# A change to a kernel

A Trainium2 kernel in raw Bass. Each change is traced through the code before it is run; then its result is given, and at the end why.

## The inputs

From the reference program:

~~~python
D_MODEL = 1024
BATCH = 1
SEQ = 256
DEPTH = 1
D_POOL = D_MODEL
POOL_GROUPS = 4
POOL_GROUP_DIM = D_POOL // POOL_GROUPS
POOL_WINDOWS = (2, 4, 8, 16)
D_MLSTM = D_MODEL
MLSTM_HEADS = 4
HEAD_DIM = D_MLSTM // MLSTM_HEADS
N_DIRS = 2
CONV_WIDTH = 5
CHUNK = 128
N_BRANCHES = 2
EPS = 1e-6
NEG_INIT = -1e30
SPLIT_SIZES = (D_POOL, D_POOL, D_MLSTM, D_MLSTM, D_MLSTM, D_MLSTM, D_MLSTM,
               2 * N_DIRS * MLSTM_HEADS, D_MODEL, D_MODEL)
D_IN = 2 * D_POOL + 5 * D_MLSTM + 2 * N_DIRS * MLSTM_HEADS + N_BRANCHES * D_MODEL
DEPTH_2 = 2
NORM_EPS = 1e-6
ROPE_THETA = 10000.0
Q_BLOCK = 128
A_HEADS = 8
A_HEAD_DIM = 64
IDX_HEADS = 8
IDX_DIM = 64
DSA_TOPK_MAX = 256
B_HEADS = 8
B_HEAD_DIM = 64
MOBA_BLOCK = 256
MOBA_TOPK = 3
MOBA_Q_CHUNK = 16
EVEN_IN_COLS = int(sum(EVEN_COLS))
EVEN_SPLITS = tuple(int(c) for c in np.cumsum(EVEN_COLS)[:-1])
EVEN_OUT_COLS = A_HEADS * A_HEAD_DIM + B_HEADS * B_HEAD_DIM
C_HEADS = 16
C_NOPE = 64
C_ROPE = 32
C_V = 64
def setup_inputs(seed=0):
    out = dict(first_inputs(seed))
    for name, value in second_inputs(seed + 1).items():
        if name != "x":
            out[name + "_2"] = value
    return out
def setup_inputs(seed=0):
    import zlib
    import numpy as np
    out = dict(_drawn_inputs(seed))
    spreads = {}
    factors = {'conv_qk_b': 6.537,
     'b_igate': 8.0,
     'attn_norm_2': 3.763,
     'ffn_norm_2': 8.0,
     'final_norm_2': 2.863,
     'mla_q_norm_2': 8.0,
     'mla_kv_norm_2': 8.0,
     'peer_w_q_2': 3.795,
     'peer_sub_keys_2': 3.802,
     'peer_u_2': 4.185,
     'peer_v_2': 3.783}
    for name, (base, spread) in spreads.items():
        noise = np.random.default_rng([zlib.crc32(name.encode()), seed]).standard_normal(out[name].shape)
        drawn = base * np.exp(spread * noise) if base else spread * noise
        out[name] = __import__('jax').numpy.asarray(drawn.astype(out[name].dtype))
    for name, factor in factors.items():
        out[name] = (out[name] * factor).astype(out[name].dtype)
    return out
~~~

## The kernel

This version passes the check below. Parts that the changes do not touch are left out, as marked.

~~~python
from contextlib import ExitStack
import numpy as np
import concourse.bass as bass
from concourse import mybir
F32 = mybir.dt.float32
F32R = mybir.dt.float32r
F16 = mybir.dt.float16
I32 = mybir.dt.int32
U32 = mybir.dt.uint32
ALU = mybir.AluOpType
ACT = mybir.ActivationFunctionType
AX = mybir.AxisListType
P = 128
S = 256
NT = S // P
D = 1024
KT = D // P
# ... lines 18 to 26 left out
F_ROWS = slice(64, 64 + ROWS)
GATES = F_ROWS.stop
CHUNK = 512
SECTIONS = ("q", "k", "u_a", "z_a", "o", "z_b", "g_a", "g_b")
SEC = {n: i for i, n in enumerate(SECTIONS)}
NSEC = len(SECTIONS)
# ... lines 33 to 39 left out
EV_COLS = EV_IW + IH
# ... lines 41 to 43 left out
MLA_COLS = MLA_CHUNKS * MLA_CHUNK
PH, NKEYS, PK = 8, 128, 16
TILE = MLA_COLS
SLOTS = 4
# ... lines 48 to 61 left out
ARENA = 37312
# ... lines 63 to 65 left out
TILES = ([("w_proj_pool", j, D) for j in range(KT)]
# ... lines 67 to 79 left out
FIRST = {}
for _m, _item in enumerate(TILES):
    FIRST.setdefault(_item[0], _m)
def build(nc, ins, out):
    with ExitStack() as ctx:
        def fixed(name, shape, dt=F32):
            start = -(-nc.sbuf_base // 32) * 32
            return ctx.enter_context(nc.sbuf_tensor(name, shape, dt)), start
        def sem(name):
            return ctx.enter_context(nc.semaphore(name))
        def rounded(name, shape, at):
            return nc.alloc_sbuf_tensor_at(name, shape, F32R, offset=at)
        BUF = SLOTS * TILE * 4
        x, x_at = fixed("x_tok", [P, NT, D])
        _, h_at = fixed("h_T", [P, KT, S])
        _, other_at = fixed("h_other", [P, KT, S])
        wbuf, wbuf_at = fixed("wbuf", [P, NW, SLOTS * TILE])
        vectors, _ = fixed("vec", [P, NVEC["vec"]])
        cst, _ = fixed("cst", [P, NCST])
        trig, _ = fixed("trig", [P, NT, 2, 48])
        _, arena_at = fixed("arena", [P, ARENA])
        def carver():
            at = arena_at
            def carve(name, shape, dt=F32, stack=None):
                nonlocal at
                start = at
                at = start + -(-int(np.prod(shape[1:])) * (2 if dt is F16 else 4) // 32) * 32
                assert at <= arena_at + 4 * ARENA, name
                return nc.alloc_sbuf_tensor_at(name, shape, dt, offset=start)
            carve.at = lambda: at
            return carve
        g = {
            "carver": carver, "rounded": rounded, "sem": sem,
            "bank": ctx.enter_context(nc.psum_tensor("bank", [P, 8, 512], F32)),
            "x": x, "wbuf": wbuf,
            "ring": wbuf[:, 0, :].rearrange("p (j c) -> p j c", c=TILE),
            "tile_hi": rounded("tile_hi", [P, SLOTS, TILE], wbuf_at + BUF),
# ... lines 117 to 122 stand in the diff
            "vec_loaded": sem("vec_loaded"), "cst_loaded": sem("cst_loaded"), "x_loaded": sem("x_loaded"),
            "in_loaded": [sem(f"in_loaded{b}") for b in range(2)],
            "ring_loaded": [sem(f"ring_loaded{j}") for j in range(SLOTS)],
            "hi_done": sem("hi_done"), "lo_done": sem("lo_done"), "used": sem("used"),
        }
        early = []
        def early_sem(name):
            early.append(sem(name))
            return early[-1]
        def late_sem(name):
            return free.pop() if free else sem(name)
        g["early"], g["early_sem"], g["late_sem"] = early, early_sem, late_sem
# ... lines 135 to 140 left out
        last = last_norm(nc, g, ins, out)
        layers = (first, even, expert0, mla, expert1, last)
        with nc.Block() as block:
            @block.sync
            def _(sp):
# ... lines 146 to 148 left out
            def _(pe):
# ... lines 150 to 152 left out
            def _(act):
# ... lines 154 to 156 left out
            def _(dve):
# ... lines 158 to 168 left out
def load_tile(sp, g, ins, m):
    if m < len(TILES):
        name, j, width = TILES[m]
        if m >= SLOTS:
            sp.wait_ge(g["lo_done"], m - SLOTS + 1)
# ... lines 174 to 178 left out
def round_tile(nc, act, g, m):
    if m < len(TILES):
        slot, width = m % SLOTS, TILES[m][2]
        act.wait_ge(g["ring_loaded"][slot], DMA * (m // SLOTS + 1))
        if m >= SLOTS:
            act.wait_ge(g["used"], m - SLOTS + 1)
        nc.scalar.activation(g["tile_hi"][:, slot, 0:width], g["ring"][:, slot, 0:width], ACT.Copy).then_inc(g["hi_done"], 1)
def rest_tile(nc, dve, g, m):
    if m < len(TILES):
        slot, width = m % SLOTS, TILES[m][2]
        dve.wait_ge(g["hi_done"], m + 1)
        nc.vector.tensor_tensor(g["tile_lo"][:, slot, 0:width], g["ring"][:, slot, 0:width],
                                g["tile_hi"][:, slot, 0:width].bitcast(F32), ALU.subtract).then_inc(g["lo_done"], 1)
def columns_product(nc, pe, g, m, out, hi, lo, ready=None):
    pe.wait_ge(g["lo_done"], m + 1)
    for k in range(KT):
        if ready is not None:
            ready(k)
        last = three_products(nc, out, g["tile_hi"][:, m % SLOTS, :], g["tile_lo"][:, m % SLOTS, :], hi[:, k, :], lo[:, k, :],
                              k, k == 0, k == KT - 1)
    last.then_inc(g["used"], 1)
def rows_product(nc, pe, g, m, sums, operands, chunks, half=None):
    slot = m % SLOTS
    pe.wait_ge(g["lo_done"], m + 1)
    for i, (hi, lo, start, stop) in enumerate(operands):
        for c, cols in enumerate(chunks[i]):
            for t in range(NT):
                last = three_products(nc, sums(c, t, cols), hi, lo, g["tile_hi"][:, slot, cols], g["tile_lo"][:, slot, cols],
# ... lines 207 to 209 left out
    last.then_inc(g["used"], 1)
def turn_columns(nc, g, pe, source, k, bank_at, turned):
    for t in range(NT):
        last = nc.tensor.transpose(g["bank"][:, bank_at, t * P:(t + 1) * P], source(t, k), const(g, "ident"))
    last.then_inc(turned, 1)
def turned_hi(nc, g, act, dst, k, bank_at, gain, turned, done):
    act.wait_ge(turned, k + 1)
    nc.scalar.activation(dst[:, k, :], g["bank"][:, bank_at, 0:S], ACT.Copy, scale=gain(k)).then_inc(done, 1)
def turned_lo(nc, g, dve, dst, hi, k, bank_at, gain, hi_done, done):
    dve.wait_ge(hi_done, k + 1)
    nc.vector.scalar_tensor_tensor(out=dst[:, k, :], in0=g["bank"][:, bank_at, 0:S], scalar=gain(k),
                                   in1=hi[:, k, :].bitcast(F32), op0=ALU.mult, op1=ALU.subtract).then_inc(done, 1)
def inverse_root(nc, dve, step, quarter, half_root, out):
# ... lines 223 to 226 left out
    nc.vector.tensor_tensor(out, out, half_root, ALU.add).then_inc(step, 1)
    dve.wait_ge(step, 3)
    nc.vector.reciprocal(out, out).then_inc(step, 1)
    dve.wait_ge(step, 4)
def three_products(nc, out, hi, lo, other_hi, other_lo, k, start, stop, **kw):
    cols = slice(k * P, (k + 1) * P)
# ... lines 233 to 238 stand in the diff
    with ExitStack() as own:
        proj_at = sb.at()
        proj = sb("proj", [P, NSEC * KT, S], stack=own)
        conv = sb("conv", [P, 2 * KT, S], stack=own)
        pooled = sb("pooled", [P, KT, S], stack=own)
# ... lines 244 to 252 stand in the diff
        pick = sb("pick", [ROWS, 2 * HEADS, P], stack=own)
        rcount = sb("rcount", [P, GROUPS, S], stack=own)
        row_post = sb("row_post", [P, D], stack=own)
        freq_pos = sb("freq_pos", [P, NT], I32, stack=own)
# ... lines 257 to 263 left out
        def section(name):
            return proj[:, SEC[name] * KT:(SEC[name] + 1) * KT, :]
# ... lines 266 to 284 left out
        PIECE, SLOTS_IN = 4 * P, 4
        PIECES = 2 * KT
        ALL = PIECES * (NSEC + 1)
        in_hi, in_lo = (g["tile_hi"][:, 2 * j:2 * j + 2, :].rearrange("p s c -> p (s c)")[:, 0:SLOTS_IN * PIECE].rearrange(
            "p (s c) -> p s c", c=PIECE) for j in range(2))
        def raw(j):
            half, column, k = j // KT, j % KT // 2, 4 * (j % 2)
            w = in_buffer(half).rearrange("p (k n) -> p k n", n=CHUNK)
# ... lines 293 to 303 stand in the diff
        sig_z = {"z_a": sig[:, :, :], "z_b": section("u_a")}
        TWO_PI = 2.0 * np.pi
        c1 = 6.28125
        c2 = float(np.float32(np.float64(TWO_PI) - c1).view(np.uint32).__and__(np.uint32(0xFFFFF000)).view(np.float32))
# ... lines 308 to 313 left out
        with nc.Block() as block:
            @block.sync
            def _(sp):
                first_loads(sp)
                with sp.Fori(1, NSEC) as i:
                    for half in range(2):
                        sp.wait_ge(in_lo_done, PIECES * i + KT * half - KT)
                        sp.dma_start(in_buffer(half), ins["w_in"][:, 2 * i + half, :]).then_inc(g["in_loaded"][half], DMA)
                for c in range(2):
                    sp.wait_ge(in_lo_done, PIECES * NSEC - KT * (1 - c))
                    sp.dma_start(in_buffer(c), ins["w_v"][:, c, :]).then_inc(g["in_loaded"][c], DMA)
                sp.wait_ge(in_lo_done, ALL)
# ... lines 326 to 328 left out
            def _(pe):
# ... lines 330 to 336 left out
                for k in range(KT):
                    pe.wait_ge(n_lo_done, k + 1)
                    for n, (w, part) in enumerate(((gate_hi, n_hi), (gate_hi, n_lo), (gate_lo, n_hi))):
                        last = nc.tensor.matmul(bank[0:GATES, 4, 0:S], w[:, k, :], part[:, k, :],
# ... lines 341 to 344 left out
                with pe.Fori(0, NSEC) as i:
                    for j in range(PIECES):
                        b, e, slot = j // 4, j // 2 % 2, j % SLOTS_IN
                        pe.wait_ge(in_lo_done, PIECES * i + j + 1)
                        if j % 4 == 0:
# ... lines 350 to 357 stand in the diff
                pe.wait_ge(gate_dve, 5)
                for q in range(PIECES):
                    c, k, slot = q // KT, q % KT, q % SLOTS_IN
                    pe.wait_ge(in_lo_done, PIECES * NSEC + q + 1)
                    for t in range(NT):
                        last = three_products(nc, bank[:, 4 + 2 * c + t, :], n_hi[:, k, :], n_lo[:, k, :],
                                              in_hi[:, slot, :], in_lo[:, slot, :], t, k == 0, k == KT - 1)
                        if k == KT - 1:
                            last.then_inc(v_done, 1)
                    if k < KT - 1:
# ... lines 368 to 374 stand in the diff
                for t in range(NT):
                    nc.scalar.activation(xn[:, t, :], x[:, t, :], ACT.Square, accum_out=square_sum[:, t:t + 1]).then_inc(square_done, 1)
                act.wait_ge(std_done, 3)
                nc.scalar.activation(half_root[:, :], quarter[:, :], ACT.Sqrt).then_inc(std_done, 1)
                act.wait_ge(early_loaded, EARLY)
                nc.scalar.activation(gate_hi[:, :, :], gate_w[:, :, :], ACT.Copy).then_inc(gate_parts, 1)
                act.wait_ge(g["vec_loaded"], 2 * DMA)
                for k in range(KT):
                    turned_hi(nc, g, act, n_hi, k, k % 4, pre_gain, x_turned, n_hi_done)
                def rounded(source, slot):
                    src, like = source
                    nc.scalar.activation(like(in_hi[:, slot, :]), src, ACT.Copy).then_inc(in_hi_done, 1)
                def behind(i, j):
                    act.wait_ge(piece_done, PIECES * i + j + 1)
                    ahead = (j + SLOTS_IN) % PIECES
                    if j in (KT - SLOTS_IN, PIECES - SLOTS_IN):
# ... lines 391 to 400 stand in the diff
                f_bias = vec(g, "gate_b", 1)[F_ROWS, :]
                for j in range(PIECES):
                    behind(0, j)
                    if j == PIECES - 1:
# ... lines 405 to 415 left out
                with act.Fori(1, NSEC - 2) as i:
                    for j in range(PIECES):
                        behind(i, j)
                for j in range(PIECES):
                    behind(NSEC - 2, j)
                    if j % 4 == 0:
                        act.wait_ge(conv_step, 2 * KT * TAPS)
# ... lines 423 to 429 stand in the diff
                        behind(NSEC - 1, j)
                    else:
                        act.wait_ge(piece_done, PIECES * (NSEC - 1) + j + 1)
                        if j == PIECES - SLOTS_IN:
# ... lines 434 to 444 stand in the diff
                    else:
                        act.wait_ge(piece_done, PIECES * NSEC + q - q // KT + 1)
                    if q == KT - SLOTS_IN:
                        act.wait_ge(g["in_loaded"][1], DMA * (NSEC + 1))
                    rounded(raw_v(q + SLOTS_IN), q % SLOTS_IN)
                    if q < 4:
                        name, k = ("z_a", "z_b")[q // 2], 4 * (q % 2)
                        act.wait_ge(pool_step, POOL_STEPS)
                        nc.scalar.activation(sig_z[name][:, k:k + 4, :], section(name)[:, k:k + 4, :], ACT.Sigmoid).then_inc(z_sig, 1)
# ... lines 454 to 456 left out
                act.wait_ge(v_done, 2 * NT)
                for c in range(2):
                    for t in range(NT):
                        nc.scalar.activation(v_one[:, t, 2 * c:2 * c + 2, 0:HD],
                                             bank[:, 4 + 2 * c + t, :].rearrange("p (h d) -> p h d", d=HD), ACT.Copy).then_inc(v_kept, 1)
# ... lines 462 to 464 left out
            def _(dve):
# ... lines 466 to 470 left out
                nc.vector.tensor_scalar(quarter[:, :], square_sum[:, :], 0.25 / D, 0.25 * EPS, ALU.mult, ALU.add).then_inc(std_done, 1)
# ... lines 472 to 477 left out
                for k in range(KT):
                    turned_lo(nc, g, dve, n_lo, n_hi, k, k % 4, pre_gain, n_hi_done, n_lo_done)
                def rest(source, slot, count):
                    src, like = source
                    dve.wait_ge(in_hi_done, count)
                    nc.vector.tensor_tensor(like(in_lo[:, slot, :]), src, like(in_hi[:, slot, :].bitcast(F32)),
# ... lines 484 to 489 stand in the diff
                f_bias = vec(g, "gate_b", 1)[F_ROWS, :]
                for j in range(4):
                    ahead(0, j)
                dve.wait_ge(gate_act, 1)
                nc.vector.tensor_scalar(gate_f[:, :], bank[F_ROWS, 4, 0:S], f_bias, 0.0, ALU.add, ALU.min).then_inc(gate_dve, 1)
# ... lines 495 to 502 left out
                nc.vector.tensor_tensor_scan(cum[0:HEADS, :], ones[0:HEADS, :], gate_f[0:HEADS, :], 0.0,
                                             ALU.mult, ALU.add).then_inc(gate_dve, 1)
                nc.vector.tensor_tensor_scan(cum[32:ROWS, ::-1], ones[32:ROWS, ::-1], gate_f[32:ROWS, ::-1], 0.0,
                                             ALU.mult, ALU.add).then_inc(gate_dve, 1)
                ahead(0, 11)
                dve.wait_ge(gate_dve, 4)
                nc.vector.scalar_tensor_tensor(out=lead[:, :], in0=bank[0:ROWS, 4, 0:S], scalar=i_bias, in1=cum[:, :],
                                               op0=ALU.add, op1=ALU.subtract).then_inc(gate_dve, 1)
# ... lines 511 to 518 left out
                nc.vector.tensor_tensor(gate_e[:, :], cum[:, :], peak[:, :], ALU.add).then_inc(gate_dve, 3)
# ... lines 520 to 531 left out
                for j, turn in ((0, 0.25), (1, 0.0)):
                    after_trig(nc.vector.tensor_scalar(turns[:, :, j, :], ang[:, :, j, :], 1.0 / TWO_PI, turn, ALU.mult, ALU.add))
# ... lines 534 to 536 left out
                for c in (c1, c2, c3):
                    after_trig(nc.vector.scalar_tensor_tensor(out=ang[:, :, :, :], in0=turns[:, :, :, :], scalar=-c, in1=ang[:, :, :, :],
                                                              op0=ALU.mult, op1=ALU.add))
                after_trig(nc.vector.tensor_scalar(ang[:, :, 0, :], ang[:, :, 0, :], np.pi / 2, None, ALU.add))
# ... lines 541 to 547 stand in the diff
                        src = proj[:, bass.ds(tile, 1), :].rearrange("p a t -> p (a t)")
                        dst = conv[:, bass.ds(tile, 1), :].rearrange("p a t -> p (a t)")
                        tap = lambda j: vec(g, "conv_w", j * 2 * KT + tile)
                        nc.vector.tensor_scalar(dst, src, tap(2), vec(g, "conv_b", tile),
                                                ALU.mult, ALU.add).then_inc(conv_step, 1)
                        for n, j in enumerate((0, 1, 3, 4)):
                            ahead(i, 4 * c + n)
                            d = j - TAPS // 2
                            to, frm = (slice(-d, S), slice(0, S + d)) if d < 0 else (slice(0, S - d), slice(d, S))
                            dve.wait_ge(conv_step, TAPS * tile + n + 1)
                            nc.vector.scalar_tensor_tensor(out=dst[:, to], in0=src[:, frm], scalar=tap(j), in1=dst[:, to],
                                                           op0=ALU.mult, op1=ALU.add).then_inc(conv_step, 1)
                pieces = PIECES * (2 + 2 * KT // 4) + SLOTS_IN
                def next_rest():
                    nonlocal pieces
# ... lines 563 to 571 stand in the diff
                for grp in range(GROUPS):
                    u = section("u_a")[:, 2 * grp:2 * grp + 2, :]
                    next_rest()
                    dve.wait_ge(pool_step, step)
                    nc.vector.tensor_copy(pad[0][:, :, 8:8 + S], u).then_inc(pool_step, 1)
                    step += 1
                    if grp:
                        nc.vector.memset(pad[0][:, :, 0:8], 0.0).then_inc(pool_step, 1)
                        nc.vector.memset(pad[0][:, :, 8 + S:16 + S], 0.0).then_inc(pool_step, 1)
                        step += 2
                    for n in range(grp + 1):
                        span = S + 16 - 2 ** (n + 1) + 1
                        next_rest()
                        dve.wait_ge(pool_step, step)
                        nc.vector.tensor_tensor(pad[(n + 1) % 2][:, :, 0:span], pad[n % 2][:, :, 0:span],
                                                pad[n % 2][:, :, 2 ** n:2 ** n + span], ALU.add).then_inc(pool_step, 1)
# ... lines 588 to 592 left out
                    dve.wait_ge(pool_step, step)
                    nc.vector.tensor_tensor(dst, total, rcount[:, grp:grp + 1, :].to_broadcast([P, 2, S]), ALU.mult).then_inc(pool_step, 1)
                    step += 1
                    next_rest()
                    dve.wait_ge(pool_step, step)
                    nc.vector.tensor_tensor(dst, dst, u, ALU.subtract).then_inc(pool_step, 1)
                    step += 1
                dve.wait_ge(conv_sig, 4)
                for k in range(0, 2 * KT, 2):
                    nc.vector.tensor_tensor(conv[:, k:k + 2, :], conv[:, k:k + 2, :], proj[:, k:k + 2, :], ALU.mult).then_inc(gated, 1)
# ... lines 603 to 605 left out
                for n, name in enumerate(("z_a", "z_b")):
                    for k in range(0, KT, 4):
                        dve.wait_ge(z_sig, 2 * n + k // 4 + 1)
                        part = section(name)[:, k:k + 4, :]
                        nc.vector.tensor_tensor(part, part, sig_z[name][:, k:k + 4, :], ALU.mult).then_inc(gated, 1)
# ... lines 611 to 613 left out
                dve.wait_ge(gate_sig, 2)
                dve.wait_ge(gated, KT + 4)
                for k in range(KT):
                    o_k, z_k = section("o")[:, k, :], section("z_b")[:, k, :]
                    nc.vector.scalar_tensor_tensor(out=o_k, in0=o_k, scalar=vec(g, "mlstm_norm", k), in1=z_k, op0=ALU.mult,
                                                   op1=ALU.mult).then_inc(gated, 1)
                dve.wait_ge(v_done, 2 * NT)
# ... lines 621 to 624 left out
def mlstm_layer(nc, g, ins, b):
    sb, bank, x = g["sb"], g["bank"], g["x"]
    sem = g["early_sem"]
    section, conv, pooled, v_one = b["section"], b["conv"], b["pooled"], b["v_one"]
    lead_T, proj = b["lead_T"], b["proj"]
# ... lines 630 to 632 left out
    a_hi, a_lo = g["a_hi"], g["a_lo"]
# ... lines 634 to 734 left out
    def vector(dve):
# ... lines 736 to 746 left out
        def ya_rest(n):
            dve.wait_ge(s["ya_hi"], n + 1)
            nc.vector.tensor_tensor(two(a_lo, n), two(y_a, n), two(a_hi, n).bitcast(F32), ALU.subtract).then_inc(s["ya_lo"], 1)
        def gate_pool(pair):
            dve.wait_ge(g["used"], M_A + 2 * pair + 2)
            part = two(sig_a, pair)
            nc.vector.tensor_tensor(part, bank[:, 5, :], part, ALU.mult).then_inc(s["pa_kept"], 1)
        def row(u):
            return (u % 2) * 32 + u // 2
        def log_decay(u):
# ... lines 757 to 759 left out
            for st in range(NT):
                nc.vector.scalar_tensor_tensor(out=logs[u % 2][:, st, :], in0=bank[:, 6 + u % 2, 0:S],
                                               scalar=lead_T[:, 0, st, row(u):row(u) + 1], in1=b["masks"][:, u % 2, st, :],
                                               op0=ALU.subtract, op1=ALU.add).then_inc(s["logs_done"], 1)
# ... lines 764 to 826 left out
        for pair in range(4):
# ... lines 828 to 830 left out
            part, both = two(sig_b, pair), two(sig_a, pair)
# ... lines 832 to 930 left out
    bank, ident = g["bank"], const(g, "ident")
# ... lines 932 to 971 left out
def attend_vector(nc, g, dve, a, s, scale, mask, on_act, out_tiles, between):
    bank = g["bank"]
# ... lines 974 to 981 left out
        for t, cols in enumerate((KEYS0, KEYS1)):
# ... lines 983 to 992 left out
    def rest_out(quad):
        k = out_tiles(quad)
        hi, lo = (g[part][:, k:k + 2, :].rearrange("p a t -> p (a t)") for part in ("a_hi", "a_lo"))
# ... lines 996 to 1012 left out
    bank = g["bank"]
# ... lines 1014 to 1017 left out
        for t, cols in enumerate((KEYS0, KEYS1)):
# ... lines 1019 to 1044 left out
            nc.vector.tensor_tensor(dst, dst, g["bank"][:, 2 * c + t, :], ALU.add).then_inc(x_done, 1)
# ... lines 1046 to 1079 left out
def even_layer(nc, g, ins):
    sb, sem, bank, x = g["carver"](), g["early_sem"], g["bank"], g["x"]
    causal, ident = const(g, "causal"), const(g, "ident")
    a_hi, a_lo = g["a_hi"], g["a_lo"]
    proj = sb("ev_proj", [P, NT, EV_COLS])
# ... lines 1085 to 1098 left out
        sem(n) for n in ("ev_idx_done", "ev_relu_done", "ev_weighed", "ev_select", "ev_mask_done"))
# ... lines 1100 to 1114 left out
        for c, cols in enumerate(CUTS[grp]):
# ... lines 1116 to 1300 left out
def mla_layer(nc, g, ins):
    sb, sem, bank, x = g["carver"](), g["late_sem"], g["bank"], g["x"]
    causal, ident = const(g, "causal"), const(g, "ident")
    a_hi, a_lo = g["a_hi"], g["a_lo"]
# ... lines 1305 to 1307 left out
    proj = sb("mla_proj", [P, NT, MLA_COLS])
# ... lines 1309 to 1332 left out
    HALVES = [slice(0, CHUNK), slice(CHUNK, D)]
# ... lines 1334 to 1370 left out
    def tensor(pe):
# ... lines 1372 to 1390 left out
        def part(k, first, last):
# ... lines 1392 to 1443 left out
    def scalar(act):
# ... lines 1445 to 1455 left out
        act.wait_ge(g["used"], M_IN + KT)
        for c in range(MLA_CHUNKS):
            copy(proj[:, 0, CUTS[c]], in_sums(c, 0, None), rstd[:, 0:1]).then_inc(kept[0], 1)
# ... lines 1459 to 1483 left out
    def vector(dve):
# ... lines 1485 to 1494 left out
        dve.wait_ge(g["used"], M_IN + KT)
        for c in range(MLA_CHUNKS):
            copy(proj[:, 1, CUTS[c]], in_sums(c, 1, None), rstd[:, 1:2]).then_inc(kept[1], 1)
        count = 0
        for k in range(KT):
# ... lines 1500 to 1507 left out
            if k == 4:
                dve.wait_ge(lat_square, 2 * NT)
                for j, width in enumerate((QR, KVR)):
                    nc.vector.tensor_scalar(lat_quarter[:, j, :], lat_sum[:, j, :], 0.25 / width, 0.25 * EPS, ALU.mult, ALU.add).then_inc(lat_std, 1)
# ... lines 1512 to 1516 left out
        def rope_in_place(count, parts, t):
# ... lines 1518 to 1526 left out
            nc.vector.tensor_tensor(x2, tmp[:, 2], tmp[:, 3], ALU.add).then_inc(rope_step, 1)
# ... lines 1528 to 1544 left out
def expert_layer(nc, g, ins, i):
    sb, bank, x = g["carver"](), g["bank"], g["x"]
    sem = g["sem"] if i == 0 else g["late_sem"]
# ... lines 1548 to 1550 left out
    M_Q, M_U, M_V = FIRST[f"peer_q{i}"], FIRST[f"peer_u{i}"], FIRST[f"peer_v{i}"]
    M_NEXT = M_V + NKEYS
    HALVES = 2 * PH
    PICKS = PH * PK
    STEP = 2 * SLOTS
    ROUNDS = NKEYS // STEP
    HALF = NKEYS // 2
    GROUP = 8
# ... lines 1559 to 1561 left out
    hidden_at = sb.at()
# ... lines 1563 to 1567 left out
    hot_first = [sb(f"{tag}_hot_first{b}", [P, 2, PAIRS, HALF, 2], F16) for b in range(2)]
    hot_second = [sb(f"{tag}_hot_second{b}", [P, PAIRS, NKEYS, 2], F16) for b in range(2)]
    square_sum, quarter, half_root, rstd = norm_buffers(sb, tag)
    flat = lambda lo, hi: hidden[:, lo:hi, :].rearrange("p a t -> p (a t)")
    q_T = hidden[:, 0:HALVES, :]
# ... lines 1573 to 1578 stand in the diff
    ring, tile_hi, tile_lo = g["ring"], g["tile_hi"], g["tile_lo"]
    h_hi, h_lo = g["a_hi"], g["a_lo"]
    hidden_hi, hidden_lo = g["hidden_hi"], g["hidden_lo"]
    lo_done, hi_done, used = g["lo_done"], g["hi_done"], g["used"]
    gain = lambda k: vec(g, "ffn_norm", i * KT + k)
# ... lines 1584 to 1590 stand in the diff
        sem(f"{tag}_{n}") for n in ("half_step", "best_step", "pick_step", "soft_step", "exps_done", "picks_turned", "picks_kept"))
    first_done, hots_done, weights_done, weighted = (
        [sem(f"{tag}_{n}{h}") for h in range(2)] for n in ("first_done", "hots_done", "weights_done", "weighted"))
    w_hi_done, w_lo_done, v_half = (sem(f"{tag}_{n}") for n in ("w_hi_done", "w_lo_done", "v_half"))
# ... lines 1595 to 1603 left out
    def v_ready(eng, c):
        if c == 0:
            eng.wait_ge(v_half, 1)
        else:
            eng.wait_ge(used, M_NEXT)
    g["v_ready"] = v_ready
    def load_table(sp, table, base):
        with sp.Fori(0, ROUNDS) as r:
            for j in range(STEP):
                sp.wait_ge(lo_done, STEP * r + base + j - SLOTS + 1)
                sp.dma_start(ring[:, (base + j) % SLOTS, 0:D], table[bass.ds(STEP * r + j, 1), :, :].rearrange("a p c -> p (a c)")).then_inc(
                    g["ring_loaded"][(base + j) % SLOTS], DMA)
    def sync(sp):
        for j in range(STEP):
            load_tile(sp, g, ins, M_Q + j)
# ... lines 1619 to 1637 left out
        for part in range(2):
# ... lines 1639 to 1649 left out
    def weigh(dve, half, n, b, weights_done, weighted):
        dve.wait_ge(weights_done, n + 1)
        part = hidden[:, half * HALF:(half + 1) * HALF, bass.ds(GROUP * n, GROUP)]
        nc.vector.scalar_tensor_tensor(out=part, in0=bank[:, 2 + b, 0:GROUP * HALF].rearrange("p (m a) -> p a m", m=GROUP),
                                       scalar=1.0 / WEIGHT_ONE, in1=part, op0=ALU.mult, op1=ALU.mult).then_inc(weighted, 1)
# ... lines 1655 to 1660 left out
    at = 0
# ... lines 1662 to 1665 left out
    half_best = [piece(HALVES * PK).rearrange("p (j k) -> p j k", k=PK) for t in range(NT)]
    half_index = [piece(HALVES * PK, U32).rearrange("p (j k) -> p j k", k=PK) for t in range(NT)]
    half_key = [piece(HALVES * PK).rearrange("p (j k) -> p j k", k=PK) for t in range(NT)]
# ... lines 1669 to 1675 left out
    def tensor(pe):
# ... lines 1677 to 1682 left out
        def seed(t):
            for c in range(2):
                nc.tensor.matmul(sums(t, c), ident, x[:, t, c * CHUNK:(c + 1) * CHUNK], start=True, stop=False, skip_group_check=True)
# ... lines 1686 to 1688 left out
        def parts_ready(k):
            pe.wait_ge(ns["part_lo"], k + 1)
            if k < 4:
                turn_x(k + 4)
# ... lines 1693 to 1702 stand in the diff
            if j == 9:
                pe.wait_ge(h_lo_done, 4)
# ... lines 1705 to 1711 stand in the diff
            for j in range(HALVES):
                if t and j % 4 == 0:
                    pe.wait_ge(sc_kept[j // 4 % 2], j // 8 + 1)
                last = nc.tensor.matmul(bank[:, j // 4, (j % 4) * P:(j % 4 + 1) * P], q_T[:, j, t * P:(t + 1) * P],
                                        keys[:, j, :], start=True, stop=True)
                if j % 4 == 3:
                    last.then_inc(sc_done, 1)
        pe.sem_inc(weighted[0], 2)
        for n in range(2):
            pe.wait_ge(sc_kept[n], 4)
        def experts(r, j):
            a, b, slot = STEP * r + j, j // 2 % 2, (M_U + j) % SLOTS
            pe.wait_ge(lo_done, a + M_U + 1)
            if j % 2 == 0:
                pe.wait_ge(bank_free, STEP // 2 * r + j // 2 + 1)
            for k in range(KT):
                last = three_products(nc, bank[:, b, (j % 2) * S:(j % 2 + 1) * S], tile_hi[:, slot, :], tile_lo[:, slot, :],
                                      h_hi[:, k, :], h_lo[:, k, :], k, k == 0, k == KT - 1)
            last.then_inc(used, 1)
# ... lines 1731 to 1747 left out
        pe.sem_inc(weighted[1], 2)
        def values(r, j, ends):
            a, slot = STEP * r + j, (M_V + j) % SLOTS
            pe.wait_ge(lo_done, a + M_V + 1)
            pe.wait_ge(w_lo_done, a + 1)
            for c in range(2):
                cols = slice(c * CHUNK, (c + 1) * CHUNK)
                for t in range(NT):
                    last = three_products(nc, sums(t, c), hidden_hi[:, j % SLOTS, :], hidden_lo[:, j % SLOTS, :], tile_hi[:, slot, cols],
                                          tile_lo[:, slot, cols], t, False, False, skip_group_check=True)
                if ends and c == 0:
                    last.then_inc(v_half, 1)
            last.then_inc(used, 1)
# ... lines 1761 to 1773 left out
    def scalar(act):
        for k in range(KT):
            turned_hi(nc, g, act, q_hi, k, TURN_BANKS[k % 4], gain, ns["turned"], ns["part_hi"])
        squares_scalar(nc, g, act, ns, x_ready, junk, square_sum)
        root_scalar(nc, act, ns, quarter[:, :], half_root[:, :])
        for j in range(HALVES):
            if j == 7:
                for k in range(4):
                    turned_hi(nc, g, act, h_hi, k, TURN_BANKS[k % 4], gain, xn_turned, h_hi_done)
# ... lines 1783 to 1791 stand in the diff
            act.wait_ge(sc_done, f + 1)
            nc.scalar.activation(half_scores[:, f // 4, (f % 4) * 4:(f % 4) * 4 + 4, :].rearrange("p j n -> p (j n)"),
                                 bank[:, f % 4, :], ACT.Copy, scale=rstd[:, f // 4:f // 4 + 1]).then_inc(sc_kept[1], 1)
        act.sem_inc(bank_free, 2)
        def rounded_u(r, j):
            slot = (M_U + j) % SLOTS
            act.wait_ge(g["ring_loaded"][slot], DMA * (2 * r + (M_U + j + SLOTS) // SLOTS + 1))
            nc.scalar.activation(tile_hi[:, slot, 0:D], ring[:, slot, 0:D], ACT.Copy).then_inc(hi_done, 1)
        def gelu(r, q):
            act.wait_ge(used, STEP * r + 2 * q + M_U + 2)
            nc.scalar.activation(hidden[:, bass.ds(STEP * r + 2 * q, 2), :].rearrange("p a t -> p (a t)"),
                                 bank[:, q % 2, :], ACT.Gelu).then_inc(bank_free, 1)
        def tile(r, j):
            if j % 2:
                gelu(r, j // 2)
            else:
                act.wait_ge(used, STEP * r + j + M_U + 1)
# ... lines 1809 to 1818 left out
        def hidden_rounded(a, slot):
            nc.scalar.activation(hidden_hi[:, slot, :], hidden[:, bass.ds(a, 1), :].rearrange("p a t -> p (a t)"), ACT.Copy).then_inc(w_hi_done, 1)
# ... lines 1821 to 1823 left out
        def value_tile(r, j):
            slot = (M_V + j) % SLOTS
            act.wait_ge(used, STEP * r + j + M_V + 1)
            act.wait_ge(g["ring_loaded"][slot], DMA * (2 * r + (M_V + j + SLOTS) // SLOTS + 1))
            nc.scalar.activation(tile_hi[:, slot, 0:D], ring[:, slot, 0:D], ACT.Copy).then_inc(hi_done, 1)
# ... lines 1829 to 1843 left out
        if i == 0:
            for c in range(2):
                v_ready(act, c)
                nc.scalar.activation(x[:, 0, c * CHUNK:(c + 1) * CHUNK], sums(0, c), ACT.Copy).then_inc(x_done[0], 1)
            round_tile(nc, act, g, M_NEXT + SLOTS - 1)
    def vector(dve):
        for k in range(KT):
            turned_lo(nc, g, dve, q_lo, q_hi, k, TURN_BANKS[k % 4], gain, ns["part_hi"], ns["part_lo"])
            if k == 3:
                rest_tile(nc, dve, g, M_Q + SLOTS - 1)
# ... lines 1854 to 1859 stand in the diff
                    turned_lo(nc, g, dve, h_lo, h_hi, k, TURN_BANKS[k % 4], gain, h_hi_done, h_lo_done)
            if j == 10:
# ... lines 1862 to 1867 stand in the diff
                                    bank[:, f % 4, :], rstd[:, f // 4:f // 4 + 1], None, ALU.mult).then_inc(sc_kept[0], 1)
        rest_tile(nc, dve, g, M_Q + HALVES - 1 + SLOTS)
        def rest(a, slot):
            slot = (M_U + slot) % SLOTS
            dve.wait_ge(hi_done, a + M_U + 1)
            nc.vector.tensor_tensor(tile_lo[:, slot, 0:D], ring[:, slot, 0:D], tile_hi[:, slot, 0:D].bitcast(F32), ALU.subtract).then_inc(lo_done, 1)
# ... lines 1874 to 1879 left out
        def top16(step, base, cells, every):
            n = len(cells)
            for half in range(2):
                cols = slice(8 * half, 8 * half + 8)
                for c, (row, val, idx) in enumerate(cells):
                    if half:
                        dve.wait_ge(step, base + 2 * n + c + 1)
                    nc.vector.max(val[:, cols], row).then_inc(step, 1)
# ... lines 1888 to 1890 left out
                for c, (row, val, idx) in enumerate(cells):
                    dve.wait_ge(step, now + c + 1)
                    nc.vector.max_index(idx[:, cols], val[:, cols], row).then_inc(step, 1)
                    if c % every == every - 1:
                        next_rest()
                if half == 0:
                    for c, (row, val, idx) in enumerate(cells):
                        dve.wait_ge(step, now + n + c + 1)
                        nc.vector.match_replace(row, val[:, cols], row, GONE).then_inc(step, 1)
# ... lines 1900 to 1940 left out
        for t in range(NT):
            dve.wait_ge(exps_done, t + 1)
            nc.vector.tensor_reduce(total[:, t, :], below[t], AX.X, ALU.add).then_inc(soft_step, 1)
# ... lines 1944 to 1961 left out
        dve.wait_ge(bank_free, 2 + HALF // 2)
# ... lines 1963 to 1976 left out
        def value_rest(a, slot, tile_slot):
            dve.wait_ge(hi_done, a + M_V + 1)
            nc.vector.tensor_tensor(tile_lo[:, tile_slot, 0:D], ring[:, tile_slot, 0:D], tile_hi[:, tile_slot, 0:D].bitcast(F32), ALU.subtract).then_inc(lo_done, 1)
            dve.wait_ge(w_hi_done, a + 1)
            part = hidden[:, bass.ds(a, 1), :].rearrange("p a t -> p (a t)")
            nc.vector.tensor_tensor(hidden_lo[:, slot, :], part, hidden_hi[:, slot, :].bitcast(F32), ALU.subtract).then_inc(w_lo_done, 1)
# ... lines 1983 to 2009 left out
def last_norm(nc, g, ins, out):
    sb, sem = g["carver"](), g["late_sem"]
# ... lines 2012 to 2023 left out
    def sync(sp):
        sp.wait_ge(g["lo_done"], len(TILES))
# ... lines 2026 to 2032 left out
    def scalar(act):
# ... lines 2034 to 2044 left out
        nc.scalar.activation(y[:, 0, :], y[:, 0, :], ACT.Copy, scale=rstd[:, 0:1]).then_inc(y_done[0], 1)
    def vector(dve):
# ... lines 2047 to 2054 left out
        nc.vector.tensor_tensor(square_sum[:, :], half_sum[:, :, 0], half_sum[:, :, 1], ALU.add).then_inc(std_done, 1)
        dve.wait_ge(std_done, 1)
        nc.vector.tensor_scalar(square_sum[:, :], square_sum[:, :], 0.25 / D, 0.25 * EPS, ALU.mult, ALU.add).then_inc(std_done, 1)
# ... lines 2058 to 2090 left out
def layout(a):
    w_in = a["w_in"][0]
    at = {"u_a": 0, "z_a": D, "q": 2 * D, "k": 3 * D, "v": 4 * D, "o": 5 * D, "z_b": 6 * D,
# ... lines 2094 to 2097 left out
    for j, bias in enumerate((a["b_igate"][0], a["b_fgate"][0])):
        for back in range(2):
            row = j * F_ROWS.start + 32 * back
# ... lines 2101 to 2151 left out
~~~

## The check

Each version is built for the chip and then run in the instruction-level simulator with its race detector on. The run must end, and the outputs must be finite and agree with the reference within bounds. A version can fail by a data race, a semaphore race, a deadlock, NaN or inf, wrong values, a read of memory that it has not written, or a refusal by the build. The simulator fills memory that was never written with NaN and refuses most reads of bytes that still belong to an earlier tile.

## Change 1, to the kernel above

~~~diff
--- before.py
+++ after.py
@@ -117,6 +117,7 @@
             "tile_lo": rounded("tile_lo", [P, SLOTS, TILE], wbuf_at + 2 * BUF),
             "a_hi": rounded("a_hi", [P, KT, S], other_at),
             "a_lo": rounded("a_lo", [P, KT, S], h_at),
+            "a_parts": rounded("a_parts", [P, 2, KT, S], h_at),
             "hidden_hi": rounded("hidden_hi", [P, SLOTS, S], x_at),
             "hidden_lo": rounded("hidden_lo", [P, SLOTS, S], x_at + SLOTS * S * 4),
             "vec": vectors, "cst": cst, "trig": trig,
@@ -233,6 +234,10 @@
     nc.tensor.matmul(out, hi[:, cols], other_hi, start=start, stop=False, **kw)
     nc.tensor.matmul(out, hi[:, cols], other_lo, start=False, stop=False, **kw)
     return nc.tensor.matmul(out, lo[:, cols], other_hi, start=False, stop=stop, **kw)
+def paired_products(nc, out, main, hi, lo, parts, other_hi, k, start, stop):
+    cols = slice(k * P, (k + 1) * P)
+    nc.tensor.matmul(out[:, main * S:(main + 1) * S], lo[:, cols], other_hi, start=start, stop=False, skip_group_check=True)
+    return nc.tensor.matmul(out, hi[:, cols], parts, start=False, stop=stop, skip_group_check=True)
 def first_layer(nc, g, ins):
     sb = g["sb"] = g["carver"]()
     sem, bank, x, wbuf = g["sem"], g["bank"], g["x"], g["wbuf"]
@@ -244,9 +249,8 @@
         sig_at = sb.at()
         sig = sb("sig", [P, KT, S], stack=own)
         gate_hi, gate_lo = (g["rounded"](f"gate_{n}", [P, KT, GATES], sig_at + i * KT * GATES * 4) for i, n in enumerate(("hi", "lo")))
-        at = sb.at()
         v_one = sb("v_one", [P, NT, HEADS, HD + 1], stack=own)
-        n_hi, n_lo = g["rounded"]("n_hi", [P, KT, S], at), g["a_lo"]
+        n_hi, n_lo, n_parts = g["a_hi"], g["a_lo"], g["a_parts"]
         mix = sb("mix", [P, GROUPS, 2, 2 * P], stack=own)
         gate_w = sb("gate_w", [P, KT, GATES], stack=own)
         masks = sb("masks", [P, 2, NT, S], stack=own)
@@ -293,11 +297,11 @@
             return w[:, k:k + 4, column * P:(column + 1) * P], lambda slot: slot.rearrange("p (k n) -> p k n", n=P)
         def raw_v(q):
             return in_buffer(q // KT)[:, q % KT * CHUNK:(q % KT + 1) * CHUNK], lambda slot: slot
-        n_hi_done, n_lo_done, in_hi_done, in_lo_done, piece_done, bank_free = (
-            sem(n) for n in ("n_hi_done", "n_lo_done", "in_hi_done", "in_lo_done", "piece_done", "bank_free"))
+        n_hi_done, n_lo_done, in_hi_done, in_lo_done, piece_done, bank_free, low_kept = (
+            sem(n) for n in ("n_hi_done", "n_lo_done", "in_hi_done", "in_lo_done", "piece_done", "bank_free", "low_kept"))
         gates_done, gate_act, gate_dve, cleared = (sem(n) for n in ("gates_done", "gate_act", "gate_dve", "gate_cleared"))
         conv_step, pool_step, conv_sig, gate_sig, z_sig, gated, v_done, v_kept = (
-            sem(n) for n in ("conv_step", "pool_step", "conv_sig", "gate_sig", "z_sig", "gated", "v_done", "v_kept"))
+            g["early_sem"](n) for n in ("conv_step", "pool_step", "conv_sig", "gate_sig", "z_sig", "gated", "v_done", "v_kept"))
         sig_flat = sig[:, :, :].rearrange("p a t -> p (a t)")
         pad = [sig_flat[:, i * 2 * (S + 16):(i + 1) * 2 * (S + 16)].rearrange("p (a t) -> p a t", a=2) for i in range(2)]
         POOL_STEPS = 1 + sum(1 + 2 * (n > 0) + n + 1 + 2 for n in range(GROUPS))
@@ -350,8 +354,8 @@
                             pe.wait_ge(bank_free, 4 * i + b + 1)
                         for n in range(4):
                             k = 4 * (j % 2) + n
-                            last = three_products(nc, bank[:, b, e * S:(e + 1) * S], in_hi[:, slot, :], in_lo[:, slot, :],
-                                                  n_hi[:, k, :], n_lo[:, k, :], n, k == 0, k == KT - 1)
+                            last = paired_products(nc, bank[:, 2 * (b % 2) + e, :], 1, in_hi[:, slot, :], in_lo[:, slot, :],
+                                                   n_parts[:, :, k, :], n_hi[:, k, :], n, k == 0, k == KT - 1)
                         last.then_inc(piece_done, 1)
                 pe.wait_ge(gate_dve, 1)
                 pe.wait_ge(gate_act, 1)
@@ -368,7 +372,7 @@
                         last.then_inc(piece_done, 1)
             @block.scalar
             def _(act):
-                act.sem_inc(bank_free, 4)
+                act.sem_inc(bank_free, 2)
                 act.wait_ge(std_done, 1)
                 nc.scalar.activation(half_root[:, :], half_root[:, :], ACT.Sqrt).then_inc(std_done, 1)
                 act.wait_ge(g["x_loaded"], DMA)
@@ -391,10 +395,10 @@
                         act.wait_ge(g["in_loaded"][ahead // KT], DMA * (i + 1 + (j + SLOTS_IN) // PIECES))
                     rounded(raw(ahead), j % SLOTS_IN)
                     if j % 4 == 3:
-                        empty_bank(i, j // 4)
-                def empty_bank(i, b):
-                    nc.scalar.activation(proj[:, bass.ds(i * KT + 2 * b, 2), :].rearrange("p e t -> p (e t)"),
-                                         bank[:, b, :], ACT.Copy).then_inc(bank_free, 1)
+                        keep_low(i, j // 4)
+                def keep_low(i, b):
+                    nc.scalar.activation(proj[:, bass.ds(i * KT + 2 * b, 2), :], bank[:, 2 * (b % 2):2 * (b % 2) + 2, 0:S],
+                                         ACT.Copy).then_inc(low_kept, 1)
                 act.wait_ge(g["in_loaded"][0], DMA)
                 for j in range(SLOTS_IN):
                     rounded(raw(j), j)
@@ -423,7 +427,7 @@
                         nc.scalar.activation(proj[:, j:j + 4, :], conv[:, j:j + 4, :], ACT.Sigmoid).then_inc(conv_sig, 1)
                     elif j % 8 == 2:
                         part = section("o")[:, j // 2 - 1:j // 2 + 3, :]
-                        act.wait_ge(bank_free, 4 + 4 * (SEC["o"] + 1))
+                        act.wait_ge(bank_free, 2 + 4 * (SEC["o"] + 1))
                         nc.scalar.activation(part, part, ACT.Sigmoid).then_inc(gate_sig, 1)
                 for j in range(PIECES):
                     if j < PIECES - SLOTS_IN:
@@ -434,11 +438,11 @@
                             act.wait_ge(g["in_loaded"][0], DMA * (NSEC + 1))
                         rounded(raw_v(j + SLOTS_IN - PIECES), j % SLOTS_IN)
                     if j == PIECES - 1:
-                        empty_bank(NSEC - 1, 3)
+                        keep_low(NSEC - 1, 3)
                 def merge_gate(j, k):
                     part = section(("g_a", "g_b")[j])[:, k, :]
                     nc.scalar.activation(part, part, ACT.Sigmoid, bias=vec(g, "b_merge", j * KT + k)).then_inc(gate_sig, 1)
-                act.wait_ge(bank_free, 4 + 4 * NSEC)
+                act.wait_ge(bank_free, 2 + 4 * NSEC)
                 for q in range(PIECES - SLOTS_IN):
                     if q % KT == KT - 1:
                         act.wait_ge(v_done, NT * (q // KT + 1))
@@ -484,6 +488,12 @@
                                             ALU.subtract).then_inc(in_lo_done, 1)
                 def ahead(i, j):
                     rest(raw((j + SLOTS_IN) % PIECES), j % SLOTS_IN, PIECES * i + j + SLOTS_IN + 1)
+                    if j % 4 == 3:
+                        add_parts(i, j // 4)
+                def add_parts(i, b):
+                    part = proj[:, bass.ds(i * KT + 2 * b, 2), :]
+                    dve.wait_ge(low_kept, 4 * i + b + 1)
+                    nc.vector.tensor_tensor(part, bank[:, 2 * (b % 2):2 * (b % 2) + 2, S:2 * S], part, ALU.add).then_inc(bank_free, 1)
                 for j in range(SLOTS_IN):
                     rest(raw(j), j, j + 1)
                 i_bias = vec(g, "gate_b", 0)[0:ROWS, :]
@@ -541,7 +551,7 @@
                 after_trig(nc.vector.tensor_scalar(ang[:, :, :, :], ang[:, :, :, :], 3.1415925, -3.1415925, ALU.min, ALU.max))
                 for j in range(PIECES):
                     ahead(1, j)
-                dve.wait_ge(bank_free, 4 + 4 * 2)
+                dve.wait_ge(bank_free, 2 + 4 * 2)
                 with dve.Fori(2, 2 + 2 * KT // 4) as i:
                     for c in range(4):
                         tile = 4 * (i - 2) + c
@@ -563,9 +573,13 @@
                     if pieces < ALL:
                         source = raw(pieces % PIECES) if pieces < PIECES * NSEC else raw_v(pieces % PIECES)
                         rest(source, pieces % SLOTS_IN, pieces + 1)
+                        behind = pieces - SLOTS_IN
+                        if behind < PIECES * NSEC and behind % 4 == 3:
+                            add_parts(behind // PIECES, behind % PIECES // 4)
                         pieces += 1
                 dve.wait_ge(small_loaded, SMALL)
                 dve.wait_ge(trig_done, 1)
+                dve.wait_ge(bank_free, 2 + 4 * (SEC["z_b"] + 1))
                 nc.vector.memset(pad[0], 0.0)
                 nc.vector.memset(pad[1], 0.0).then_inc(pool_step, 1)
                 step = 1
@@ -1573,6 +1587,7 @@
     keys = flat(16, 24).rearrange("p (j n) -> p j n", n=NKEYS)
     xn = flat(24, 32).rearrange("p (t d) -> p t d", t=NT)
     q_hi, q_lo = (g["rounded"](f"{tag}_q_{n}", [P, KT, S], hidden_at + row * S * 4) for n, row in (("hi", 32), ("lo", 40)))
+    q_parts = g["rounded"](f"{tag}_q_parts", [P, 2, KT, S], hidden_at + 32 * S * 4)
     junk = flat(48, 56).rearrange("p (t d) -> p t d", t=NT)
     half_scores = flat(96, 112).rearrange("p (t j n) -> p t j n", t=NT, j=HALVES)
     scratch = flat(112, 128)
@@ -1584,7 +1599,7 @@
     keys_loaded = sem(f"{tag}_keys_loaded")
     ns = {n: sem(f"{tag}n_" + n) for n in NORM_SEMS}
     xn_done, xn_turned, h_hi_done, h_lo_done = (sem(f"{tag}_{n}") for n in ("xn_done", "xn_turned", "h_hi_done", "h_lo_done"))
-    q_kept, sc_done = sem(f"{tag}_q_kept"), sem(f"{tag}_sc_done")
+    q_low, q_kept, sc_done = (sem(f"{tag}_{n}") for n in ("q_low", "q_kept", "sc_done"))
     sc_kept = [sem(f"{tag}_sc_kept{n}") for n in range(2)]
     bank_free = sem(f"{tag}_bank_free")
     half_step, best_step, pick_step, soft_step, exps_done, picks_turned, picks_kept = (
@@ -1693,10 +1708,16 @@
         x_ready(pe, 1)
         seed(1)
         for j in range(HALVES):
-            if j >= 4 and j % 2 == 0:
-                pe.wait_ge(q_kept, j // 2 - 1)
-            columns_product(nc, pe, g, M_Q + j, bank[:, 2 + j // 2 % 2, (j % 2) * S:(j % 2 + 1) * S], q_hi, q_lo,
-                            None if j else parts_ready)
+            slot = (M_Q + j) % SLOTS
+            if j >= 2:
+                pe.wait_ge(q_kept, j - 1)
+            pe.wait_ge(lo_done, M_Q + j + 1)
+            for k in range(KT):
+                if j == 0:
+                    parts_ready(k)
+                last = paired_products(nc, bank[:, 2 + j % 2, :], 0, tile_hi[:, slot, :], tile_lo[:, slot, :],
+                                       q_parts[:, :, k, :], q_hi[:, k, :], k, k == 0, k == KT - 1)
+            last.then_inc(used, 1)
             if j == 6:
                 pe.wait_ge(xn_done, NT)
                 turn_normed(0)
@@ -1705,7 +1726,7 @@
                 turn_normed(4)
         pe.wait_ge(h_lo_done, KT)
         seed(0)
-        pe.wait_ge(q_kept, HALVES // 2)
+        pe.wait_ge(q_kept, HALVES)
         pe.wait_ge(keys_loaded, DMA)
         pe.wait_ge(h_lo_done, KT)
         for t in range(NT):
@@ -1783,9 +1804,8 @@
             if j == 10:
                 for k in range(4, KT):
                     turned_hi(nc, g, act, h_hi, k, TURN_BANKS[k % 4], gain, xn_turned, h_hi_done)
-            if j % 2:
-                act.wait_ge(used, M_Q + j + 1)
-                nc.scalar.activation(q_T[:, j - 1:j + 1, :].rearrange("p a t -> p (a t)"), bank[:, 2 + j // 2 % 2, :], ACT.Copy).then_inc(q_kept, 1)
+            act.wait_ge(used, M_Q + j + 1)
+            nc.scalar.activation(q_T[:, j, :], bank[:, 2 + j % 2, S:2 * S], ACT.Copy).then_inc(q_low, 1)
             round_tile(nc, act, g, M_Q + j + SLOTS)
         act.wait_ge(ns["rstd_step"], 4)
         for f in range(1, 8, 2):
@@ -1854,6 +1874,9 @@
         root_vector(nc, dve, ns, square_sum[:, :], quarter[:, :], half_root[:, :], rstd[:, :])
         for t in range(NT):
             nc.vector.tensor_scalar(xn[:, t, :], x[:, t, :], rstd[:, t:t + 1], None, ALU.mult).then_inc(xn_done, 1)
+        def keep_query(j):
+            dve.wait_ge(q_low, j + 1)
+            nc.vector.tensor_tensor(q_T[:, j, :], bank[:, 2 + j % 2, 0:S], q_T[:, j, :], ALU.add).then_inc(q_kept, 1)
         for j in range(HALVES - 1):
             if j == 7:
                 for k in range(4):
@@ -1862,6 +1885,8 @@
                 for k in range(4, KT):
                     turned_lo(nc, g, dve, h_lo, h_hi, k, TURN_BANKS[k % 4], gain, h_hi_done, h_lo_done)
             rest_tile(nc, dve, g, M_Q + j + SLOTS)
+            keep_query(j)
+        keep_query(HALVES - 1)
         for f in range(0, 8, 2):
             dve.wait_ge(sc_done, f + 1)
             nc.vector.tensor_scalar(half_scores[:, f // 4, (f % 4) * 4:(f % 4) * 4 + 4, :].rearrange("p j n -> p (j n)"),
~~~

### Trace

1. The diff, in order.
 - `a_parts` `[P,2,KT,S]` F32R is laid over `h_at`.
 - `paired_products` issues two matmuls, with N=256 and N=512.
 - `n_hi` moves from the bytes under `v_one` to `a_hi`; `n_parts` is added.
 - Semaphore `low_kept` is new; eight first-layer semaphores now come from `early_sem`.
 - The first-layer PE loop uses bank `2*(b%2)+e`.
 - `bank_free` starts at 2 instead of 4.
 - `empty_bank` becomes `keep_low`, on columns 0:S of two banks.
 - The `bank_free` waits on ACT and DVE change their constants.
 - `add_parts` is added on DVE inside `ahead` and `next_rest`, with one new DVE wait for 2+4*6.
 - In the expert, `q_parts`, `q_low`, a bank per `j` (2+j%2), per-`j` `q_kept`, and `keep_query` on DVE.

2. Layout of `a_parts`. `h_T` and `h_other` are consecutive `fixed` allocations of 8*256*4 = 8192 bytes, a multiple of 32, so `other_at = h_at + 8192`. Half 0 is `a_lo`, half 1 is `a_hi`. In the expert, `q_parts` starts at row 32; half 0 is `q_hi` (row 32) and half 1 is `q_lo` (row 40). The two orders differ, and `main` differs with them: 1 and 0.

3. Arithmetic, first layer, `main`=1. At k=0, `lo*n_hi` goes to columns 256:512 with start. Then `hi*parts` goes to all 512 without start. Is 0:256 stale? The Trainium skill on PSUM says the starting matmul clears the written-bits of the whole 2 KiB bank on the quadrants written; M=128 covers all four. So 0:256 overwrites and 256:512 adds. For k=1..7 nothing starts. Columns 0:256 hold hi*lo, columns 256:512 hold lo*hi+hi*hi, and their sum is the old result. With `main`=0 the halves swap, and `q_T` copies S:2S then adds 0:S. N=512 is exactly one bank.

4. Who writes the parts before PE reads them? `turned_hi` writes `n_hi`, and `turned_lo` writes `n_lo` after `hi_done`. The gate loop on PE has `pe.wait_ge(n_lo_done, k + 1)` for all k before the Fori, which covers both halves by address. In the expert, `parts_ready(k)` waits `part_lo >= k+1` before each k of j=0. Does anything else live in `a_hi` during the first layer? The placement of `xn` is in lines left out, so no finding can rest on it. Later writers of `a_hi` in `mlstm_layer` are likewise in lines left out.

5. First-layer banks. Trip i=0: b=0 uses banks 0,1 and needs `bank_free` 1; b=1 uses 2,3 and needs 2; both come from `sem_inc(bank_free, 2)`. b=2 returns to 0,1 and needs 3, the first `add_parts`. Middle, i=3, b=1: needs 14 = 2+12, which is add (2,3), the previous user of banks 2,3. Last, i=7, b=3: needs 32, add (7,1), again the same pair. The old user is always gone. ACT reads after `piece_done` for j%4==3; DVE reads after `low_kept >= 4i+b+1`. ACT, DVE and PE never share a bank at once.

6. Operands. The add takes one PSUM input `[P,2,256]`, one SBUF input `proj`, and an fp32 SBUF output on DVE. It uses the same `bass.ds(i*KT+2b,2)` as ACT's copy. Legal on the stated rules.

7. Can the new wait inside `ahead` close a cycle? `ahead(i,3)` first does `rest` of piece 7, then waits for `keep_low(i,0)`. ACT reaches that after `piece_done` 16i+4, whose pieces were split earlier. PE pieces 4..7 need no later add; piece 8 needs add b=0. Progress holds. In the conv Fori, `ahead(5,15)` needs `keep_low(5,3)`, before ACT's `conv_step` 80 wait in section 6. ACT's gate lines in section 0 are left out.

8. `next_rest`: `pieces` starts at 16*6+4 = 100. At 103, `behind` = 99, giving add (6,0); at 131, `behind` = 127, giving add (7,3). From 132 on no adds follow. All 32 remaining pieces of sections 6 and 7 get their 8 adds, reaching 34.

9. ACT's `act.wait_ge(bank_free, 2 + 4 * NSEC)` used to be met by ACT itself; now it needs the 32nd `next_rest` call. DVE's `z_sig` wait needs ACT past that line. Are there 32 calls before it? The printed lines give grp+3 per group, 18 in all; lines 588 to 592 and 603 to 605, which may hold more, are left out. Old code already needed 29 calls there, because ACT's q=0 waits for `piece_done` 129. All 44 must precede `v_done`. Three calls remain undetermined, so this stays a risk and not a finding. ACT supplies what they need: j=12..15 round up to count 132, then `keep_low(7,3)` follows.

10. Readers of `proj`. DVE conv starts after 10 = sections 0 and 1. The pool copy of `u_a` follows the new wait for 26, which covers sections through `z_b`; DVE's own completion is thereby enforced, which the skill requires for VectorE read-after-write. ACT's `o` sigmoid waits 22 = through section 4, and z and merge gates wait 34. All match the new base of 2.

11. Semaphore ordering. `bank_free` is raised by ACT's 2, then only by DVE, whose first add follows `low_kept`, which follows that ACT instruction. The counts are unambiguous. The eight moved semaphores are raised in the first layer; the clear that feeds `free` is in lines left out. It also covers the mLSTM and even layers' semaphores, which are used later.

12. Expert banks. j=2 waits `q_kept` 1 (add of j=0, bank 2); j=9 waits 8 (add of j=7, bank 3); j=15 waits 14. ACT copies after `used` M_Q+j+1; DVE adds after `q_low` j+1. Scores wait `q_kept` 16 before touching banks 2 and 3.

13. Expert cycles. At j=7 DVE needs `h_hi_done`, and ACT needs PE's turn after j=6. PE's j=6 needs `q_kept` 5, already given. PE's wait `h_lo_done` 4 after j=9 is met by DVE's j=7; PE's j=9 needs `keep_query(7)`, which needs only ACT's j=7. `keep_query(15)` waits `q_low` 16, with no score dependence. `used` still rises once per j.

14. Weighing. Arithmetic, bank reuse, wait constants and expert handshakes close. The riskiest new access is DVE's add from the two shared banks, closed by `dve.wait_ge(low_kept, 4 * i + b + 1)` and PE's wait on `bank_free`. Residual risks are ACT's new dependence on the 32nd `next_rest` and bytes of `a_hi` in unprinted lines. No printed line leads to a failure, so a pass is the likelier result.

Verdict before the run: it passes the check (chance of passing: 77 in 100).

### Result

The version read memory that it had not written, or went out of bounds.

~~~text
RuntimeError: Attempt to read data for sbuf tensor a_parts_53 (id: 18) accessed memory that's potentially conflicting with
  - a_hi_51 (line 91, 
~~~

## Trying a fix

The message, cut after `a_hi_51 (line 91, `, says that a read through `a_parts` meets bytes that belong to `a_hi`. The change makes `n_hi = g["a_hi"]` and `n_lo = g["a_lo"]`, so `turned_hi` and `turned_lo` write through those two tensors. `paired_products` then reads `n_parts[:, :, k, :]` through a third tensor on the same bytes. The waits on `n_lo_done` order the data, but the bytes still belong to the writers' tensors. The line that adds `"a_parts"` as a separate allocation set this off. `q_parts` over `q_hi` and `q_lo` repeats it. A repair has to give writers and readers one tensor. Making the halves slices of `a_parts` in `build`, not only in `first_layer`, keeps later layers on the same tensor as well.

~~~diff
--- before.py
+++ after.py
@@ -116,6 +116,4 @@
             "tile_hi": rounded("tile_hi", [P, SLOTS, TILE], wbuf_at + BUF),
             "tile_lo": rounded("tile_lo", [P, SLOTS, TILE], wbuf_at + 2 * BUF),
-            "a_hi": rounded("a_hi", [P, KT, S], other_at),
-            "a_lo": rounded("a_lo", [P, KT, S], h_at),
             "a_parts": rounded("a_parts", [P, 2, KT, S], h_at),
             "hidden_hi": rounded("hidden_hi", [P, SLOTS, S], x_at),
@@ -127,4 +125,5 @@
             "hi_done": sem("hi_done"), "lo_done": sem("lo_done"), "used": sem("used"),
         }
+        g["a_lo"], g["a_hi"] = (g["a_parts"][:, half, :, :] for half in range(2))
         early = []
         def early_sem(name):
@@ -1587,6 +1586,6 @@
     keys = flat(16, 24).rearrange("p (j n) -> p j n", n=NKEYS)
     xn = flat(24, 32).rearrange("p (t d) -> p t d", t=NT)
-    q_hi, q_lo = (g["rounded"](f"{tag}_q_{n}", [P, KT, S], hidden_at + row * S * 4) for n, row in (("hi", 32), ("lo", 40)))
     q_parts = g["rounded"](f"{tag}_q_parts", [P, 2, KT, S], hidden_at + 32 * S * 4)
+    q_hi, q_lo = (q_parts[:, half, :, :] for half in range(2))
     junk = flat(48, 56).rearrange("p (t d) -> p t d", t=NT)
     half_scores = flat(96, 112).rearrange("p (t j n) -> p t j n", t=NT, j=HALVES)
~~~

Every printed write and read of the split parts now goes through `a_parts` or `q_parts`, with the addresses unchanged: low is half 0 in `a_parts`, high is half 0 in `q_parts`. No memory or semaphore is added. The halves become slices instead of tensors, which a left-out use may not accept. The run stopped early, so a later fault, such as `xn` on these bytes or the 32nd `next_rest`, may still be hidden. A pass is likelier than not. Chance of passing: 77 in 100.

The patched version passed the check.

The run confirms the three hunks together: the accesses as patched meet no refusal. No run tested the `q_parts` hunk alone, and the patched version was not run on a chip. The addresses, instructions and waits are those of the failing version, so the patch only quiets the check's rule on owners. It gives up no overlap and no part of the change, and the printed code shows no further place to mend.

## Why change 1 failed

The deciding rule comes from the check's text and the message: most reads, this matmul's among them, must go through the tensor that last wrote the bytes, or a view of it. Nothing ever writes under the name `a_parts`. The refused reader is PE's first-layer Fori, the only place that reads `n_parts`.

A chip sees only addresses, and `pe.wait_ge(n_lo_done, k + 1)` over all k orders both halves before the Fori. By the code only the checker objects; a chip was not run.

In the passing kernel `three_products` read `n_hi` and `n_lo` separately, each under the name that wrote it.

The trace in hindsight. Step 4 left a check out: what it said of the waits on `n_lo_done`, "which covers both halves by address", is true of the order, but it did not ask under which tensor the bytes were written. Step 2 had already worked out that `a_parts` lies over `a_lo` and `a_hi`, and stopped at the layout. The check's text says that most reads of "bytes that still belong to an earlier tile" are refused. Three separate `rounded(...)` calls are three tensors, and no printed instruction has `a_parts` or `q_parts` as its output. Those facts give the failure at the first read of `n_parts`.

The other numbers recount correctly: 18 printed `next_rest` calls, the 32nd call for add (7,3), 44 in all, `bank_free` reaching 34. Step 9's doubt about ACT's wait is not a fault: the patched version keeps those lines and passes. Step 14 ranked the two-bank add as the riskiest access, though its waits hold, and left the aliased read out. Its sentence "No printed line leads to a failure" was false: the printed read of `n_parts` does.

To carry over. When a change lays a wider tensor over existing ones to read them in a single operand, check that the bytes are written under that tensor or slices of it; matching addresses and semaphore order do not satisfy this simulator.
